# Moving the decode state's row-to-column turn in the Mamba stage from selecting matmuls in PSUM bank 2 to full transposes in bank 7

A Trainium2 kernel in raw Bass, reviewed for correctness before it was run.

## The reference

~~~python
import jax, jax.numpy as jnp
from jax import lax
import numpy as np
D_MODEL = 1024
BATCH = 1
SEQ = 256
DEPTH = 2
DEC_BATCH = 8
DEC_SEQ = 1
PAST_LEN = 1024
PAGE_SIZE = 128
N_A_LAYERS = DEPTH // 2
N_B_LAYERS = DEPTH - N_A_LAYERS
D_PLE = 256
D_FF = 2816
EPS = 1e-6
SSM_EXPAND = 2
D_INNER = SSM_EXPAND * D_MODEL
SSM_HEAD_DIM = 64
SSM_HEADS = D_INNER // SSM_HEAD_DIM
SSM_GROUPS = 8
HEADS_PER_GROUP = SSM_HEADS // SSM_GROUPS
D_STATE = 128
CONV_W = 4
CONV_DIM = D_INNER + 2 * SSM_GROUPS * D_STATE
SSD_CHUNK = 128
ATT_HEAD_DIM = 64
ATT_HEADS = D_MODEL // ATT_HEAD_DIM
ATT_KV_HEADS = 4
ATT_GROUP = ATT_HEADS // ATT_KV_HEADS
WINDOW = 128
Q_BLOCK = 128
ROPE_THETA = 10000.0
kernel_name = "yoco_mamba2_swa_sink_macaron_decoder_step"
F32 = jnp.float32
def rmsnorm(x, g):
    xf = x.astype(F32)
    y = xf * lax.rsqrt(jnp.mean(xf * xf, axis=-1, keepdims=True) + EPS)
    return (y * g.astype(F32)).astype(x.dtype)
def swiglu(x, wi, wo):
    gt, up = jnp.split(x @ wi, 2, axis=-1)
    return (jax.nn.silu(gt) * up) @ wo
def rope(x, pos):
    half = x.shape[-1] // 2
    inv = ROPE_THETA ** (-jnp.arange(half, dtype=F32) / half)
    ang = pos.astype(F32)[:, None] * inv[None, :]
    cos = jnp.cos(ang)[None, :, None, :]
    sin = jnp.sin(ang)[None, :, None, :]
    xf = x.astype(F32)
    x1, x2 = xf[..., :half], xf[..., half:]
    return jnp.concatenate([x1 * cos - x2 * sin, x2 * cos + x1 * sin], axis=-1).astype(x.dtype)
def ssd_scan(x, dt, a, bm, cm, h0):
    bsz, t_len = x.shape[:2]
    L = min(SSD_CHUNK, t_len)
    t_pad = -(-t_len // L) * L
    pad = t_pad - t_len
    if pad:
        def pw(arr):
            return jnp.pad(arr, [(0, 0), (0, pad)] + [(0, 0)] * (arr.ndim - 2))
        x, dt, bm, cm = pw(x), pw(dt), pw(bm), pw(cm)
    nc = t_pad // L
    G, E, P, N = SSM_GROUPS, HEADS_PER_GROUP, SSM_HEAD_DIM, D_STATE
    xf = x.astype(F32).reshape(bsz, nc, L, G, E, P)
    dtc = dt.astype(F32).reshape(bsz, nc, L, G, E)
    bc = bm.astype(F32).reshape(bsz, nc, L, G, N)
    cc = cm.astype(F32).reshape(bsz, nc, L, G, N)
    xdt = xf * dtc[..., None]
    cum = jnp.cumsum(dtc * a.reshape(G, E), axis=2)
    cum_t = jnp.moveaxis(cum, 2, -1)
    causal = jnp.tril(jnp.ones((L, L), dtype=bool))
    seg = cum_t[..., :, None] - cum_t[..., None, :]
    decay = jnp.exp(jnp.where(causal, seg, -jnp.inf))
    cb = jnp.einsum('bclgn,bcsgn->bcgls', cc, bc)
    y_intra = jnp.einsum('bcgels,bcsgep->bclgep', cb[:, :, :, None] * decay, xdt)
    cum_last = cum[:, :, -1]
    to_end = jnp.exp(cum_last[:, :, None] - cum)
    s_chunk = jnp.einsum('bclgn,bclgep->bcgepn', bc, xdt * to_end[..., None])
    def step(h, inp):
        s_c, dec_c = inp
        return h * dec_c[..., None, None] + s_c, h
    h_init = h0.astype(F32).reshape(bsz, G, E, P, N)
    h_last, h_in = lax.scan(step, h_init, (jnp.moveaxis(s_chunk, 1, 0), jnp.moveaxis(jnp.exp(cum_last), 1, 0)))
    h_in = jnp.moveaxis(h_in, 0, 1)
    y_inter = jnp.einsum('bclgn,bcgepn->bclgep', cc, h_in) * jnp.exp(cum)[..., None]
    y = (y_intra + y_inter).reshape(bsz, t_pad, SSM_HEADS, P)[:, :t_len]
    return y, h_last.reshape(bsz, SSM_HEADS, P, N)
def mamba2_mixer(u, w_in, conv_w, conv_b, dt_bias, a_log, d_skip, norm_g, w_out, ssm0, conv0):
    bsz, t_len, _ = u.shape
    z, xbc, dt_raw = jnp.split(u @ w_in, [D_INNER, D_INNER + CONV_DIM], axis=-1)
    xbc_full = jnp.concatenate([conv0.astype(xbc.dtype), xbc], axis=1)
    conv = conv_b + sum(xbc_full[:, k:k + t_len] * conv_w[k] for k in range(CONV_W))
    xbc_act = jax.nn.silu(conv)
    xs, bm, cm = jnp.split(xbc_act, [D_INNER, D_INNER + SSM_GROUPS * D_STATE], axis=-1)
    xs = xs.reshape(bsz, t_len, SSM_HEADS, SSM_HEAD_DIM)
    bm = bm.reshape(bsz, t_len, SSM_GROUPS, D_STATE)
    cm = cm.reshape(bsz, t_len, SSM_GROUPS, D_STATE)
    dt = jax.nn.softplus(dt_raw.astype(F32) + dt_bias.astype(F32))
    a = -jnp.exp(a_log.astype(F32))
    y, h_last = ssd_scan(xs, dt, a, bm, cm, ssm0)
    y = y + d_skip.astype(F32)[:, None] * xs.astype(F32)
    gated = y.reshape(bsz, t_len, D_INNER) * jax.nn.silu(z.astype(F32))
    gg = gated.reshape(bsz, t_len, SSM_GROUPS, D_INNER // SSM_GROUPS)
    gg = gg * lax.rsqrt(jnp.mean(gg * gg, axis=-1, keepdims=True) + EPS)
    out = (gg.reshape(bsz, t_len, D_INNER) * norm_g.astype(F32)).astype(u.dtype) @ w_out
    return out, h_last.astype(ssm0.dtype), xbc_full[:, -(CONV_W - 1):].astype(conv0.dtype)
def shared_kv(x, kv_norm, w_kv, k_norm, pos):
    bsz, t_len, _ = x.shape
    k, v = jnp.split(rmsnorm(x, kv_norm) @ w_kv, 2, axis=-1)
    k = k.reshape(bsz, t_len, ATT_KV_HEADS, ATT_HEAD_DIM)
    v = v.reshape(bsz, t_len, ATT_KV_HEADS, ATT_HEAD_DIM)
    return rope(rmsnorm(k, k_norm), pos), v
def window_attention(q, k_all, v_all, hist_valid, sinks):
    bsz, t_len = q.shape[:2]
    qb = Q_BLOCK if t_len % Q_BLOCK == 0 else t_len
    nb = t_len // qb
    kspan = qb + WINDOW
    starts = jnp.arange(nb) * qb
    kidx = starts[:, None] + jnp.arange(kspan)[None, :]
    tq = starts[:, None] + jnp.arange(qb)[None, :]
    kb = jnp.take(k_all, kidx, axis=1)
    vb = jnp.take(v_all, kidx, axis=1)
    qg = q.reshape(bsz, nb, qb, ATT_KV_HEADS, ATT_GROUP, ATT_HEAD_DIM)
    s = jnp.einsum('bnqkgd,bnskd->bnkgqs', qg, kb).astype(F32) * (ATT_HEAD_DIM ** -0.5)
    rel = (WINDOW + tq)[:, :, None] - kidx[:, None, :]
    mask = (rel >= 0) & (rel <= WINDOW)
    if not hist_valid:
        mask = mask & (kidx[:, None, :] >= WINDOW)
    s = jnp.where(mask[None, :, None, None], s, -jnp.inf)
    sink = jnp.broadcast_to(sinks.astype(F32).reshape(ATT_KV_HEADS, ATT_GROUP)[None, None, :, :, None, None], s.shape[:-1] + (1,))
    prob = jax.nn.softmax(jnp.concatenate([s, sink], axis=-1), axis=-1)[..., :-1]
    o = jnp.einsum('bnkgqs,bnskd->bnqkgd', prob.astype(vb.dtype), vb)
    return o.reshape(bsz, t_len, ATT_HEADS * ATT_HEAD_DIM)
def trunk(x, p, ssm0, conv0, k_hist, v_hist, pos0, hist_valid, w):
    bsz, t_len, _ = x.shape
    pos = pos0 + jnp.arange(t_len)
    new_ssm, new_conv = [], []
    k_all = v_all = None
    for i in range(DEPTH):
        x = x + 0.5 * swiglu(rmsnorm(x, w['ffn1_norm'][i]), w['ffn1_wi'][i], w['ffn1_wo'][i])
        h = rmsnorm(x, w['mix_norm'][i])
        if i < N_A_LAYERS:
            out, h_last, c_last = mamba2_mixer(h, w['ssm_in'][i], w['ssm_conv_w'][i], w['ssm_conv_b'][i], w['ssm_dt_bias'][i], w['ssm_a_log'][i], w['ssm_d'][i], w['ssm_norm'][i], w['ssm_out'][i], ssm0[i], conv0[i])
            new_ssm.append(h_last)
            new_conv.append(c_last)
        else:
            j = i - N_A_LAYERS
            q = (h @ w['w_q'][j]).reshape(bsz, t_len, ATT_HEADS, ATT_HEAD_DIM)
            q = rope(rmsnorm(q, w['q_norm'][j]), pos)
            out = window_attention(q, k_all, v_all, hist_valid, w['attn_sinks'][j]) @ w['w_o'][j]
        x = x + out
        x = x + 0.5 * swiglu(rmsnorm(x, w['ffn2_norm'][i]), w['ffn2_wi'][i], w['ffn2_wo'][i])
        gate = jax.nn.sigmoid(rmsnorm(x, w['ple_norm'][i]) @ w['ple_gate'][i])
        x = x + gate * (p[i] @ w['ple_proj'][i])
        if i == N_A_LAYERS - 1:
            k_new, v_new = shared_kv(x, w['kv_norm'], w['w_kv'], w['k_norm'], pos)
            k_all = jnp.concatenate([k_hist.astype(k_new.dtype), k_new], axis=1)
            v_all = jnp.concatenate([v_hist.astype(v_new.dtype), v_new], axis=1)
    return x, jnp.stack(new_ssm), jnp.stack(new_conv), k_all[:, -WINDOW:], v_all[:, -WINDOW:]
def setup_inputs(seed: int = 0) -> dict:
    key = jax.random.key(seed)
    ks = list(jax.random.split(key, 48))
    cnt = [0]
    def nk():
        cnt[0] += 1
        return ks[cnt[0] - 1]
    def nrm(shape, scale):
        return scale * jax.random.normal(nk(), shape, F32)
    def gain(shape):
        return 1.0 + nrm(shape, 0.02)
    dt0 = jnp.exp(jax.random.uniform(nk(), (N_A_LAYERS, SSM_HEADS), F32, np.log(1e-3), np.log(1e-1)))
    d = {
        'x_prompt': nrm((BATCH, SEQ, D_MODEL), 1.0),
        'x_sample': nrm((DEC_BATCH, DEC_SEQ, D_MODEL), 1.0),
        'state_ssm': nrm((N_A_LAYERS, DEC_BATCH, SSM_HEADS, SSM_HEAD_DIM, D_STATE), 0.5),
        'state_conv': nrm((N_A_LAYERS, DEC_BATCH, CONV_W - 1, CONV_DIM), 1.0),
        'cache_k': nrm((DEC_BATCH, WINDOW, ATT_KV_HEADS, ATT_HEAD_DIM), 1.0),
        'cache_v': nrm((DEC_BATCH, WINDOW, ATT_KV_HEADS, ATT_HEAD_DIM), 1.0),
        'p_prompt': nrm((DEPTH, BATCH, SEQ, D_PLE), 1.0),
        'p_sample': nrm((DEPTH, DEC_BATCH, DEC_SEQ, D_PLE), 1.0),
        'ffn1_norm': gain((DEPTH, D_MODEL)),
        'ffn1_wi': nrm((DEPTH, D_MODEL, 2 * D_FF), D_MODEL ** -0.5),
        'ffn1_wo': nrm((DEPTH, D_FF, D_MODEL), D_FF ** -0.5),
        'mix_norm': gain((DEPTH, D_MODEL)),
        'ffn2_norm': gain((DEPTH, D_MODEL)),
        'ffn2_wi': nrm((DEPTH, D_MODEL, 2 * D_FF), D_MODEL ** -0.5),
        'ffn2_wo': nrm((DEPTH, D_FF, D_MODEL), D_FF ** -0.5),
        'ple_norm': gain((DEPTH, D_MODEL)),
        'ple_gate': nrm((DEPTH, D_MODEL, D_MODEL), D_MODEL ** -0.5),
        'ple_proj': nrm((DEPTH, D_PLE, D_MODEL), D_PLE ** -0.5),
        'ssm_in': nrm((N_A_LAYERS, D_MODEL, D_INNER + CONV_DIM + SSM_HEADS), D_MODEL ** -0.5),
        'ssm_conv_w': nrm((N_A_LAYERS, CONV_W, CONV_DIM), CONV_W ** -0.5),
        'ssm_conv_b': nrm((N_A_LAYERS, CONV_DIM), 0.01),
        'ssm_dt_bias': dt0 + jnp.log(-jnp.expm1(-dt0)),
        'ssm_a_log': jnp.log(jax.random.uniform(nk(), (N_A_LAYERS, SSM_HEADS), F32, 1.0, 16.0)),
        'ssm_d': gain((N_A_LAYERS, SSM_HEADS)),
        'ssm_norm': gain((N_A_LAYERS, D_INNER)),
        'ssm_out': nrm((N_A_LAYERS, D_INNER, D_MODEL), D_INNER ** -0.5),
        'kv_norm': gain((D_MODEL,)),
        'w_kv': nrm((D_MODEL, 2 * ATT_KV_HEADS * ATT_HEAD_DIM), D_MODEL ** -0.5),
        'k_norm': gain((ATT_HEAD_DIM,)),
        'w_q': nrm((N_B_LAYERS, D_MODEL, ATT_HEADS * ATT_HEAD_DIM), D_MODEL ** -0.5),
        'q_norm': gain((N_B_LAYERS, ATT_HEAD_DIM)),
        'attn_sinks': nrm((N_B_LAYERS, ATT_HEADS), 1.0),
        'w_o': nrm((N_B_LAYERS, ATT_HEADS * ATT_HEAD_DIM, D_MODEL), (ATT_HEADS * ATT_HEAD_DIM) ** -0.5),
    }
    return d
def reference(x_prompt, x_sample, state_ssm, state_conv, cache_k, cache_v, p_prompt, p_sample,
              ffn1_norm, ffn1_wi, ffn1_wo, mix_norm, ffn2_norm, ffn2_wi, ffn2_wo,
              ple_norm, ple_gate, ple_proj,
              ssm_in, ssm_conv_w, ssm_conv_b, ssm_dt_bias, ssm_a_log, ssm_d, ssm_norm, ssm_out,
              kv_norm, w_kv, k_norm, w_q, q_norm, attn_sinks, w_o):
    w = {'ffn1_norm': ffn1_norm, 'ffn1_wi': ffn1_wi, 'ffn1_wo': ffn1_wo, 'mix_norm': mix_norm,
         'ffn2_norm': ffn2_norm, 'ffn2_wi': ffn2_wi, 'ffn2_wo': ffn2_wo,
         'ple_norm': ple_norm, 'ple_gate': ple_gate, 'ple_proj': ple_proj,
         'ssm_in': ssm_in, 'ssm_conv_w': ssm_conv_w, 'ssm_conv_b': ssm_conv_b, 'ssm_dt_bias': ssm_dt_bias,
         'ssm_a_log': ssm_a_log, 'ssm_d': ssm_d, 'ssm_norm': ssm_norm, 'ssm_out': ssm_out,
         'kv_norm': kv_norm, 'w_kv': w_kv, 'k_norm': k_norm, 'w_q': w_q, 'q_norm': q_norm,
         'attn_sinks': attn_sinks, 'w_o': w_o}
    bp = x_prompt.shape[0]
    ssm0_p = jnp.zeros((N_A_LAYERS, bp, SSM_HEADS, SSM_HEAD_DIM, D_STATE), x_prompt.dtype)
    conv0_p = jnp.zeros((N_A_LAYERS, bp, CONV_W - 1, CONV_DIM), x_prompt.dtype)
    kv0_p = jnp.zeros((bp, WINDOW, ATT_KV_HEADS, ATT_HEAD_DIM), x_prompt.dtype)
    y_prompt, ssm_p, conv_p, k_p, v_p = trunk(x_prompt, p_prompt, ssm0_p, conv0_p, kv0_p, kv0_p, 0, False, w)
    y_sample, ssm_s, conv_s, k_s, v_s = trunk(x_sample, p_sample, state_ssm, state_conv, cache_k, cache_v, PAST_LEN, True, w)
    return (y_prompt, y_sample, ssm_p, conv_p, k_p, v_p, ssm_s, conv_s, k_s, v_s)
_drawn_inputs = setup_inputs
def setup_inputs(seed=0):
    import zlib
    import numpy as np
    out = dict(_drawn_inputs(seed))
    spreads = {}
    factors = {'ffn1_norm': 4.184,
     'ffn2_norm': 7.418,
     'ple_norm': 200.0,
     'ssm_conv_b': 3.54,
     'ssm_d': 32.261,
     'ssm_norm': 4.169,
     'kv_norm': 7.723,
     'k_norm': 7.262,
     'q_norm': 34.507,
     'attn_sinks': 200.0}
    for name, (base, spread) in spreads.items():
        noise = np.random.default_rng([zlib.crc32(name.encode()), seed]).standard_normal(out[name].shape)
        drawn = base * np.exp(spread * noise) if base else spread * noise
        out[name] = __import__('jax').numpy.asarray(drawn.astype(out[name].dtype))
    for name, factor in factors.items():
        out[name] = (out[name] * factor).astype(out[name].dtype)
    return out
~~~

## The kernel before

This version passed the check below.

Parts that the change does not touch are left out, as marked.

~~~python
from contextlib import ExitStack
import numpy as np
import concourse.bass as bass
from concourse import mybir
F32 = mybir.dt.float32
F32R = mybir.dt.float32r
ACT = mybir.ActivationFunctionType
ALU = mybir.AluOpType
AX = mybir.AxisListType
P = 128
D = 1024
KT = D // P
T = 256
SEQS = 8
N = T + SEQS
FT = 2816 // P
EPS = 1e-6
HEADS = 32
XT = 16
G = 8
CT = 32
WINDOW = 128
AH = 16
RING = 4
UNIT = KT * P
HALF = UNIT // 2
WARM = 30
PAD = 16
LOW = FT * N + PAD
SCALE = 64 ** -0.5
STAGES = [("f1i0", 2 * FT), ("f1o0", FT), ("sin", 49), ("sout", XT), ("f2i0", 2 * FT), ("pp0", 2), ("f2o0", FT), ("pg0", 8),
          ("f1i1", 2 * FT), ("kv", 4), ("f1o1", FT), ("q", 8), ("pp1", 2), ("o", 8), ("f2i1", 2 * FT), ("f2o1", FT), ("pg1", 8)]
NU = sum(n for _, n in STAGES)
# ... lines 34 to 42 left out
BSTAGE = {"f1o0": 0, "sout": 1, "f2o0": 2, "f1o1": 3, "o": 4, "f2o1": 5}
NORM = {"f1i0": 0, "sin": 1, "f2i0": 2, "pg0": 3, "f1i1": 4, "q": 5, "f2i1": 6, "pg1": 7}
POOLED = ["sin", "f2i0", "pg0", "f1i1", "q", "f2i1", "pg1"]
XREADY = {"f1i0": 0, "sin": 8, "f2i0": 16, "pg0": 24, "f1i1": 32, "q": 40, "f2i1": 48, "pg1": 56}
HREADY = {"f1o0": 0, "sout": FT, "f2o0": FT + XT, "f1o1": 2 * FT + XT, "o": 3 * FT + XT, "f2o1": 3 * FT + XT + 8}
C_ID, C_TRI, C_ONE, C_BLK, C_ROT, C_COS, C_SIN, C_MASK = 0, 128, 256, 384, 512, 640, 640 + N, 640 + 2 * N
C_IND, C_SEL = C_MASK + 384, C_MASK + 388
C_EPS = C_SEL + G
C_WIN = C_EPS + 1
C_EPQ = C_WIN + 38
C_SGN = C_EPQ + 1
NC_ = C_SGN + 1
G_F1, G_MIX, G_F2, G_PLE, G_KV = 0, 16, 32, 48, 64
V_CW, V_CB, V_D, V_NG, V_ALOG, V_DTB, V_KN, V_QN, V_SINKD, V_SINK = 72, 200, 232, 248, 264, 265, 266, 267, 268, 269
V_QS = 269 + AH
NV = V_QS + 1
DT_STEPS = 10
ATANH = (0.14006083166778943, 0.14000885871391391, 0.20010764547514603, 0.33333208128558084)
Z_FIRST = [0, 1, 2]
Z_AFTER = {0: [3, 4], 1: [5], 2: [6], 3: [7], 4: [8], 5: [9], 6: [10], 7: [11, 12, 13, 14, 15]}
SIN = [("dt", 0)] + [("z", _t) for _t in Z_FIRST]
for _g in range(G):
    SIN += [("conv", 4 * _g + _k) for _k in range(4)] + [("z", _t) for _t in Z_AFTER[_g]]
CONV_TILE = [t_ for _g in range(G) for t_ in (16 + _g, 24 + _g, 2 * _g, 2 * _g + 1)]
LAST_CONV = [SIN.index(("conv", 4 * _g + 3)) for _g in range(G)]
PRE_AT = 7
CHUNK_AT = [14, 17, 21, 25, 30, 35, 41, 46]
DEC_CONV_AT = [e_ + 1 for e_ in LAST_CONV]
DEC_SILU_AT = [e_ + 2 for e_ in LAST_CONV]
DEC_PROD_AT = [14] + [e_ + 3 for e_ in LAST_CONV[1:]]
DEC_AT = [16, 19, 23, 27, 32, 37, 43, 46]
GATE_AT = [19, 22, 26, 30, 36, 46, 48, 50]
NORM_AT = [t_ + 1 for t_ in GATE_AT]
SUMS_AT = [t_ + (g_ in (1, 3, 4)) for g_, t_ in enumerate(NORM_AT)]
ROOT_AT = [SUMS_AT[3], NORM_AT[7]]
APPLY_AT = 43
SLOTS = ROOT_AT[1] + 1
SPREAD_AT = [7, 8]
# ... lines 81 to 93 left out
PAIRS = 8
Q_ROUNDS = [U0["q"] // RING, (U0["q"] + 6 + PAIRS) // RING + 1]
QUERY_BANK = [0, 1, 3, 1, 0, 1, 0, 1]
EMBED_BANK = [0, 1, 2, 1, 2, 1, 6, 5]
FIRST_EMBED_BANK = [4, 5, 6, 7] + [(A0["pp0"] + _m) % 4 for _m in range(4)]
POOL_SQUARES = 3
# ... lines 100 to 103 left out
def trunk_kernel(nc, weights, xT, g1, pT, cst, vec, convst, ssm0, kcT, vc_in, ck, cv,
                 y_out, ssm_p, conv_t, kv_p, ssm_s, conv_h, k_old, v_old, kv_new):
    dtx_rows = nc.dram_tensor("dtx_rows", (G, SEQS * 256), F32, kind="Internal").ap()
    stat_rows = nc.dram_tensor("stat_rows", (G, N), F32, kind="Internal").ap()
    with ExitStack() as ctx:
        def sb(name, shape, dt=F32):
            return ctx.enter_context(nc.sbuf_tensor(name, shape, dt))
        def sem(name):
            return ctx.enter_context(nc.semaphore(name))
# ... lines 113 to 119 left out
        with nc.sbuf_tensor("under", [P, 2 * FT * N + PAD], F32) as under:
# ... lines 121 to 124 left out
            isc = under[:, LOW + 18 * N:LOW + 18 * N + 256]
            crow = under[:, LOW + 18 * N + 256:LOW + 18 * N + 512]
            c_pad = [under[:, LOW + 18 * N + 512 + 258 * b:LOW + 18 * N + 770 + 258 * b] for b in range(2)]
            late_b5 = under[:, LOW + 14 * N:LOW + 14 * N + 2048]
# ... lines 129 to 136 left out
        with nc.sbuf_tensor("xh2", [P, KT, N], F32R) as xh2, nc.sbuf_tensor("xl2", [P, KT, N], F32R) as xl2:
# ... lines 138 to 148 left out
        bank = [ctx.enter_context(nc.psum_tensor(f"bank{b}", [P, 512], F32)) for b in range(4)]
        scores_ = ctx.enter_context(nc.psum_tensor("bank45", [P, 2, 512], F32))
        bank += [scores_[:, 0, :], scores_[:, 1, :]]
        turned = ctx.enter_context(nc.psum_tensor("bank67", [P, 2, 512], F32))
        bank += [turned[:, 0, :], turned[:, 1, :]]
        ident, tri, ones = cs[:, C_ID:C_ID + P], cs[:, C_TRI:C_TRI + P], cs[:, C_ONE:C_ONE + P]
        eps = cs[:, C_EPS:C_EPS + 1]
        blk, rot = cs[:, C_BLK:C_BLK + P], cs[:, C_ROT:C_ROT + P]
# ... lines 157 to 210 left out
        dec_sel = sem("dec_sel")
        dec_read = sem("dec_read")
        dec_y = sem("dec_y")
        dtx_tr = sem("dtx_tr")
# ... lines 215 to 299 left out
        da_bc = sb("da_bc", [P, SEQS, HEADS])
        da_d = sb("da_d", [P, XT, SEQS])
        dt_d = sb("dt_d", [P, XT, SEQS])
        dtx_d = sb("dtx_d", [P, G, SEQS, 2])
# ... lines 304 to 328 left out
        w1 = [guf[:, 576 + 16 * b:592 + 16 * b].rearrange("p (k s) -> p k s", k=2) for b in range(2)]
        w2 = [guf[:, 608 + 16 * b:624 + 16 * b].rearrange("p (k s) -> p k s", k=2) for b in range(2)]
        hwork = guf[:, 512:768].rearrange("p (k s) -> p k s", k=CT)
        st = guf[:, 768:768 + N]
# ... lines 333 to 402 left out
        def _(pe):
# ... lines 404 to 512 left out
            def key_turn():
# ... lines 514 to 517 left out
                for c in range(2):
                    for n_ in range(2):
                        mm = pe.transpose(bank[5][:, 256 * c + 128 * n_:256 * c + 128 * n_ + 128], vf[:, n_, 128 * c:128 * c + 128], ident)
                mm.then_inc(v_tr, 1)
            def turn(t):
# ... lines 523 to 558 left out
            def transposes(t):
# ... lines 560 to 564 left out
                for b in range(2):
                    for n_ in range(3):
                        mm = pe.transpose(bank[6 + b][:, 128 * n_:128 * n_ + 128], probs[t % 2][:, b, 128 * n_:128 * n_ + 128], ident)
                mm.then_inc(p_tr, 1)
            def weighted_sum(t):
# ... lines 570 to 584 left out
            def decode_scores():
# ... lines 586 to 588 left out
                for q in range(SEQS):
                    for kp in range(2):
                        c_ = 512 * kp + 64 * q
                        pe.matmul(bank[0][64 * kp:64 * kp + 64, 0:128], spread_q[:, c_:c_ + 64], kc[:, kp, q, :], start=q == 0, stop=q == SEQS - 1)
                pe.wait_ge(dec_d, 1)
                pe.matmul(bank[0][:, 128:129], prod, ones[:, 0:1], start=True, stop=True).then_inc(dec_p, 1)
            def decode_turn():
                pe.wait_ge(dec_d, 2)
                pe.transpose(bank[0][:, 256:384], dP[:, 0:128], ident)
                pe.matmul(bank[0][:, 384:512], ones, dgP, start=True, stop=True).then_inc(dec_p, 1)
            def decode_values(kp):
                pe.wait_ge(dec_d, 3)
                for q in range(SEQS):
                    for b in range(2):
                        c_ = 32 * kp + 4 * q
                        r_ = 64 * kp + 32 * b + 4 * q
                        mm = pe.matmul(bank[0][64 * b:64 * b + 64, c_:c_ + 4], vc[:, q, 64 * (2 * kp + b):64 * (2 * kp + b) + 64],
                                       pTd[:, r_:r_ + 4], start=True, stop=True)
                if kp == 1:
# ... lines 608 to 660 left out
                    unit_b(stage, u, s, j, after, range(8), False, h0_ + j + 1)
                pe.wait_ge(lo_ready, U0[stage] + n)
                pe.wait_ge(hl_ready, h0_ + n)
                for m in range(KT):
                    for j in (n - 2, n - 1):
                        mm = split_products(bank[m][:, 0:N], (U0[stage] + j) % RING, m, hh[:, j, :], hl[:, j, :], False, j == n - 1)
                    if m < KT - 1:
                        mm.then_inc(b_done, 1)
                mm.then_inc(unit_used, 2)
            def embed(stage, layer):
                pe.wait_ge(pl_ready, layer + 1)
                for j in range(2):
                    u, _, s = unit(U0[stage], 0, j)
                    pe.wait_ge(lo_ready, u + 1)
                    for m in range(4):
                        if j == 0:
                            if m == 1:
                                pe.wait_ge(dtx_row, 1)
                            pe.wait_ge(a_free, A0[stage] + 1)
                        else:
                            pe.wait_ge(a_free, A0[stage] + m + 1)
                        for k in range(2):
                            mm = split_products(bank[FIRST_EMBED_BANK[4 * j + m]][:, 0:N], s, 2 * m + k, ph[:, k, :], pl[:, k, :], k == 0, k == 1)
                        mm.then_inc(unit_used if m == 3 else pj_done, 1)
            def embed_piece(n):
                j, m = n // 4, n % 4
                pe.wait_ge(pl_ready, 2)
                pe.wait_ge(lo_ready, U0["pp1"] + j + 1)
                if n < 2:
                    pe.wait_ge(a_free, A0["q"] + 7 + n + 4)
                elif n == 2:
                    pe.wait_ge(m_ready, PAIRS)
                elif n < 6:
                    pe.wait_ge(a_free, A0["pp1"] + n - 2 + 1 + 4)
                elif n == 6:
                    pe.wait_ge(p_read, PAIRS - 1)
                else:
                    pe.wait_ge(s_exp, PAIRS)
                for k in range(2):
                    mm = split_products(bank[EMBED_BANK[n]][:, 0:N], (U0["pp1"] + j) % RING, 2 * m + k, ph[:, k, :], pl[:, k, :], k == 0, k == 1)
                mm.then_inc(unit_used if m == 3 else pj_done, 1)
            def chunk_in(k):
                g, c = k // 2, k % 2
                r = slice(128 * c, 128 * c + 128)
                if c == 0:
                    pe.wait_ge(conv_act, 4 * g + 4)
                if k > 0:
                    pe.wait_ge(ssd_read, k)
                    pe.wait_ge(ssd_cb, k)
                pe.matmul(bank[4][:, 0:128], xact[:, 16 + g, r], xact[:, 24 + g, r], start=True, stop=True)
                pe.transpose(bank[4][:, 128:256], xact[:, 16 + g, r], ident)
                pe.transpose(bank[4][:, 256:384], xact[:, 2 * g, r], ident)
                pe.transpose(bank[4][:, 384:512], xact[:, 2 * g + 1, r], ident).then_inc(ssd_in, 1)
                pe.wait_ge(ssd_sel, k + 1)
                diff = bank[5][:, 0:512]
                if k == 0:
                    pe.wait_ge(pre_const, 1)
                    pe.matmul(diff, ident_r, mask_r.unsqueeze(1).to_broadcast([P, 4, P]), start=True, stop=False, skip_group_check=True)
                else:
                    pe.wait_ge(mask_set, k)
                pe.matmul(diff, diffLg[k % 2], diffR[c], start=False, stop=True, skip_group_check=True).then_inc(ssd_diff, 1)
            def chunk_out(k):
                g, c = k // 2, k % 2
                yb = bank[6]
                pe.wait_ge(ssd_mm, k + 1)
                if k == 0:
                    pe.wait_ge(pre_a, 3)
                if g >= 1 and c == 0:
                    pe.wait_ge(ssd_y, g)
                for h in range(4):
                    pe.matmul(yb[64 * (h % 2):64 * (h % 2) + 64, 256 * (h // 2) + 128 * c:256 * (h // 2) + 128 * c + 128],
                              xdt[k % 2][:, 64 * h:64 * h + 64], Dm[k % 2][:, 128 * h:128 * h + 128],
                              start=h < 2, stop=c == 0, skip_group_check=True)
                if k > 0:
                    pe.wait_ge(ssd_carry, k)
                mm = pe.matmul(bank[3][:, 0:256], cbb[k % 2][:, 128:256], xte[k % 2], start=True, stop=True)
                if c == 1:
                    mm = pe.matmul(bank[3][:, 256:512], xact[:, 24 + g, 128:256], h1, start=True, stop=True)
                mm.then_inc(ssd_part, 1)
            def add_inter(g):
                pe.wait_ge(ssd_isc, g + 1)
                for n_ in range(2):
                    mm = pe.matmul(bank[6][:, 256 * n_ + 128:256 * n_ + 256], isc[:, 128 * n_:128 * n_ + 128], ident,
                                   start=False, stop=True, skip_group_check=True)
                mm.then_inc(ssd_tr, 1)
            def decode_rows(g):
                pe.wait_ge(h0_landed[H0_BUF[g]], 16 * h0_turn(g))
                pe.wait_ge(dec_act, g + 1)
                if g > 0:
                    pe.wait_ge(dec_copied, g)
                else:
                    pe.wait_ge(pre_a, 3)
                for q in range(SEQS):
                    mm = pe.matmul(bank[7][32 * (q % 4):32 * (q % 4) + 32, 0:256], c_pad[g % 2][:, 32 * q:32 * q + 32],
                                   h0buf[H0_BUF[g]][:, 256 * q:256 * q + 256], start=q < 4, stop=q >= 4)
                mm.then_inc(h0_used, 1)
            def decode_columns(g):
                pe.wait_ge(dec_copied, g + 1)
                pe.wait_ge(dec_prod, g + 1)
                if g > 0:
                    pe.wait_ge(dec_read, g)
                if DEC_AT[g] + 1 > NORM_AT[3]:
                    pe.wait_ge(gated_std, 1)
                c_ = N + 24 * g
                for t in range(2):
                    pe.matmul(bank[2][:, c_ + 8 * t:c_ + 8 * t + 8], crow[:, 128 * t:128 * t + 128],
                              ident.rearrange("p (j w) -> p w j", w=32)[:, 0:2, :], start=True, stop=True)
                pe.matmul(bank[2][:, c_ + 16:c_ + 24], ones, bc_d[:, g, :], start=True, stop=True).then_inc(dec_sel, 1)
            def norm_sums(g):
                if g < G - 1:
                    pe.wait_ge(gated_pair, g + 1)
                else:
                    pe.wait_ge(gated_sq, G)
                pe.wait_ge(dec_read, [d_ + 1 < SUMS_AT[g] for d_ in DEC_AT].count(True))
                if g >= 4:
                    pe.wait_ge(gated_std, 1)
                rows = bank[2][32 * (g % 4):32 * (g % 4) + 32, 0:N]
                tiles = 1 if g < G - 1 else 2
                for k in range(tiles):
                    mm = pe.matmul(rows, ones[:, 0:32], gsq[:, k, :], start=k == 0, stop=k == tiles - 1)
                mm.then_inc(gated_sum, 1)
            def sin_unit(j):
                u, _, s = unit(U0["sin"], 0, j)
                out = bank[sin_bank(j)]
                pe.wait_ge(lo_ready, u + 1)
                if j < 7:
                    pe.wait_ge(b_free, sin_bank(j) + 1)
                else:
                    pe.wait_ge(a_free, A0["sin"] + (j - 2 if j < 9 else j + 3))
                for k in range(KT):
                    mm = split_products(out[:, 0:N], s, k, xh[:, k, :], xl[:, k, :], k == 0, k == KT - 1)
                mm.then_inc(unit_used, 1)
            def pre_tokens():
                pe.wait_ge(dt_a_step, 6)
                pe.transpose(bank[4][:, 0:64], dd[:, 0:128], ident[0:64, 0:64])
                pe.transpose(bank[4][:, 64:128], dd[:, 128:256], ident[0:64, 0:64]).then_inc(pre_p, 1)
            def pre_sums():
                pe.wait_ge(pre_d, 1)
                for c in range(2):
                    dta = da4[c][:, 0:HEADS]
                    pe.matmul(bank[5][:, 64 * c:64 * c + 32], tri, dta, start=True, stop=True)
                    pe.matmul(bank[5][:, 64 * c + 32:64 * c + 64], ones, dta, start=True, stop=True)
                    mm = pe.matmul(bank[2][:, 128 * c:128 * c + 128], da4[c], tri, start=True, stop=True)
                mm.then_inc(pre_p, 1)
                pe.wait_ge(pre_d, 2)
                pe.matmul(bank[7][:, 0:256], ones[32:64, :], dgl[32:64], start=True, stop=True)
                pe.matmul(bank[6][:, 0:256], ones[0:32, :], dgl[0:32], start=True, stop=True).then_inc(pre_p, 1)
            def dtx_rows_out():
                pe.wait_ge(b_free, 8 * 1 + 6)
                pe.wait_ge(dec_prod, G)
                pe.transpose(bank[5][:, 0:P], dtx_d[:, :, :, :].rearrange("p g s t -> p (g s t)"), ident).then_inc(dtx_tr, 1)
            warm_up()
            ffn_in("f1i0", None)
            stage_b("f1o0", FT, "sin")
            for s_ in range(len(SIN)):
                if s_ == 1:
                    unit_pair("sin", 0)
                elif s_ > 1:
                    sin_unit(s_)
                if s_ == PRE_AT:
                    pre_tokens()
                if s_ == PRE_AT + 3:
                    pre_sums()
                for g in range(G):
                    if s_ == CHUNK_AT[g] + 3:
                        add_inter(g)
                if s_ in DEC_AT:
                    decode_rows(DEC_AT.index(s_))
                for g in range(G):
                    if s_ == CHUNK_AT[g]:
                        chunk_in(2 * g)
                    if s_ == CHUNK_AT[g] + 1:
                        chunk_in(2 * g + 1)
                        chunk_out(2 * g)
                    if s_ == CHUNK_AT[g] + 2:
                        chunk_out(2 * g + 1)
                if s_ in SUMS_AT:
                    norm_sums(SUMS_AT.index(s_))
                if s_ - 1 in DEC_AT:
                    decode_columns(DEC_AT.index(s_ - 1))
            pe.wait_ge(ssd_read, 2 * G)
            pe.wait_ge(ssd_exp, 2 * G)
            sout_part(0, (4, 5, 7))
            add_inter(G - 1)
            pe.wait_ge(a_free, A0["f2i0"] + 4)
            sout_part(0, (1, 0))
            sout_part(1, (4, 5))
            norm_sums(G - 2)
            sout_part(1, (7, 1, 0))
            pe.wait_ge(ssd_carry, 2 * G)
            sout_part(0, (3,))
            pe.wait_ge(ssd_y, G)
            sout_part(0, (6,))
            norm_sums(G - 1)
            sout_part(1, (3, 6))
            sout_part(2, (4, 5, 7, 1, 0, 3, 6))
            pe.wait_ge(gated_std, 2)
# ... lines 858 to 915 left out
        def _(act):
# ... lines 917 to 1105 left out
            def copy_rows(g):
                act.wait_ge(h0_used, g + 1)
                if g > 0:
                    act.wait_ge(dec_sel, g)
                act.activation(crow, bank[7][:, 0:256], ACT.Copy).then_inc(dec_copied, 1)
            def high_z(t):
                act.wait_ge(gn_ready, t + 1)
# ... lines 1113 to 1124 left out
            for s_ in range(SLOTS):
# ... lines 1126 to 1165 left out
                if s_ == PRE_AT + 5:
# ... lines 1167 to 1172 left out
                    for b in range(2):
                        hs = slice(64 * b, 64 * b + 64)
                        spread = lambda ps: ps[hs, 0:256].rearrange("p (s k b) -> p b k s", s=SEQS, b=2)[:, b]
                        act.activation(da_d[hs, :, :], spread(bank[6]), ACT.Exp)
                        ins = act.activation(dt_d[hs, :, :], spread(bank[7]), ACT.Copy)
                    ins.then_inc(pre_a, 1)
# ... lines 1179 to 1277 left out
            act.activation(vtok, bank[5][:, :].rearrange("p (c n) -> p c n", c=2), ACT.Copy).then_inc(v_tok, 1)
            act.activation(ident_r, ident, ACT.Copy)
            act.activation(mask_all, mask, ACT.Copy).then_inc(mask_ready, 1)
            ahead("q", 0, 0)
# ... lines 1282 to 1324 left out
        def _(dve):
# ... lines 1326 to 1508 left out
            for m in range(POOL_SQUARES + 1, KT):
                dve.wait_ge(sq_ready, m - POOL_SQUARES + 1)
                link(dve, dve_step, steps, dve.tensor_tensor(rest, rest, sq3[:, m, :], ALU.add))
            dve.wait_ge(first_part, 1)
            dve.tensor_tensor(sq3[:, 0, :], sq3[:, 0, :], rest, ALU.add).then_inc(first_sum, 1)
            low_unit(*unit(0, 0, 3))
            ffn_in("f1i0", "f1o0", 0)
            ahead_all("f1o0", FT)
            add_b("f1o0", FT, 0.5, G_MIX, "sin")
            dve.memset(xraw[:, :, 0:3], 0.0)
            t_, e_, m_, r_, q_, s2_, a_ = (xact[:, 8 + k, 0:66] for k in range(7))
            n_dt = [0]
            def dt_step(ins):
                link(dve, dt_d_step, n_dt, ins)
            def dt_take():
                dve.wait_ge(unit_used, U0["sin"] + 1 + RING)
                for q in range(4):
                    r, c = slice(32 * q, 32 * q + 32), slice(66 * q, 66 * q + 66)
                    ins = dve.tensor_tensor(t_[r], bank[0][r, c], rstd[r, c], ALU.mult)
                ins.then_inc(a_free, 1)
            def dt_series(ks):
                for k in ks:
                    dt_step(dve.scalar_tensor_tensor(out=a_, in0=a_, scalar=k, in1=s2_, op0=ALU.add, op1=ALU.mult))
            def dt_start():
                dve.wait_ge(dt_a_step, 5)
                dt_step(dve.reciprocal(r_, r_))
                dt_step(dve.tensor_tensor(q_, e_, r_, ALU.mult))
                dt_step(dve.tensor_tensor(s2_, q_, q_, ALU.mult))
                dt_step(dve.tensor_scalar(a_, s2_, ATANH[0], None, ALU.mult))
            def dt_end():
                dt_step(dve.scalar_tensor_tensor(out=a_, in0=a_, scalar=1.0, in1=q_, op0=ALU.add, op1=ALU.mult))
                dt_step(dve.scalar_tensor_tensor(out=a_, in0=a_, scalar=2.0, in1=m_, op0=ALU.mult, op1=ALU.add))
                dt_step(dve.tensor_scalar(t_, a_, avec[:, :], -1.0, ALU.mult, ALU.mult))
                assert n_dt[0] == DT_STEPS
            def conv_in(s_, c):
                if c >= 4:
                    dve.wait_ge(tail_copied, c - 3)
                take(xraw[:, c % 4, 3:3 + N], "sin", s_)
            def conv_taps(c):
                out, xr = xact[:, CONV_TILE[c], 0:T], xraw[:, c % 4, :]
                dve.wait_ge(conv_first, c + 1)
                for k in range(3):
                    if k > 0:
                        dve.wait_ge(conv_sum, 3 * c + k)
                    dve.scalar_tensor_tensor(out=out, in0=xr[:, k:k + T], scalar=vs[:, V_CW + CT * k + c:V_CW + CT * k + c + 1], in1=out,
                                             op0=ALU.mult, op1=ALU.add).then_inc(conv_sum, 1)
            def z_take(s_, t):
                if t == 8:
                    dve.wait_ge(hist_ready, 1)
                    dve.wait_ge(conv_out, 16)
                take(zs[:, t, :], "sin", s_)
            def pre_tokens():
                dve.wait_ge(pre_p, 1)
                for c in range(2):
                    dve.tensor_copy(dtT[c], bank[4][:, 64 * c + 32:64 * c + 64])
                    ins = dve.tensor_copy(da4[c].rearrange("p (k h) -> p k h", k=4), bank[4][:, 64 * c:64 * c + 32].unsqueeze(1).to_broadcast([P, 4, HEADS]))
                ins.then_inc(pre_d, 1)
                for k in (0, 32):
                    ins = dve.tensor_tensor(dgl[k:k + 32], ident[k:k + 32, k:k + 32].unsqueeze(1).to_broadcast([32, SEQS, HEADS]),
                                            dd[k:k + 32, T:N].unsqueeze(2).to_broadcast([32, SEQS, HEADS]), ALU.mult)
                ins.then_inc(pre_d, 1)
            def pre_sums():
                dve.wait_ge(pre_p, 2)
                cum_ps = bank[5][:, 0:128].rearrange("p (c k h) -> p c k h", c=2, k=2)
                dve.tensor_copy(tok[:, :, 0, :], cum_ps[:, :, 0, :])
                link(dve, dve_step, steps, dve.tensor_copy(tok[:, :, 2, :], cum_ps[:, :, 1, :]))
                dve.tensor_tensor(tok[:, :, 1, :], tok[:, :, 2, :], tok[:, :, 0, :], ALU.subtract).then_inc(pre_d, 1)
                dve.wait_ge(pre_a, 1)
                for k in (32, 96):
                    ins = dve.tensor_tensor(cum4[k:k + 32], bank[2][k:k + 32, 0:256], cum4[k:k + 32].bitcast(F32), ALU.subtract)
                link(dve, dve_step, steps, ins)
            def pre_diff(c):
                R = diffR[c].rearrange("p (k l) -> p k l", k=4)
                ind = lambda n0, n1: cs[n0:n1, C_IND:C_IND + 4].unsqueeze(2).to_broadcast([n1 - n0, 4, P])
                cum_ = cum4[:, P * c:P * c + P].bitcast(F32)
                dve.tensor_tensor(R[0:64], cum_[0:64].unsqueeze(1).to_broadcast([64, 4, P]), ind(0, 64), ALU.mult)
                ins = dve.tensor_scalar(diffL[c][64:128], cum_[64:128], -1.0, None, ALU.mult)
                ins.then_inc(pre_d, 1)
            def pre_decode():
                dve.wait_ge(pre_a, 2)
                dve.tensor_tensor(tok[:, :, 1, :], tok[:, :, 1, :], small[:, N:N + 64].rearrange("p (c h) -> p c h", c=2), ALU.mult).then_inc(tok_ready, 1)
            def decode_read(g):
                dve.wait_ge(dec_sel, g + 1)
                if g == 0:
                    dve.wait_ge(pre_a, 3)
                if g >= 2:
                    dve.wait_ge(dec_y, g - 1)
                c_ = N + 24 * g
                dve.tensor_tensor(w1[g % 2], bank[2][:, c_ + 16:c_ + 24].unsqueeze(1).to_broadcast([P, 2, SEQS]),
                                  dtx_d[:, g].rearrange("p s t -> p t s"), ALU.mult)
                dve.tensor_tensor(w2[g % 2], bank[2][:, c_:c_ + 16].rearrange("p (k s) -> p k s", k=2), da_d[:, 2 * g:2 * g + 2, :], ALU.mult).then_inc(dec_read, 1)
            def by_head(a):
                return a.rearrange("p (h w) -> p h w", h=4)
            def heads(a):
                return a.unsqueeze(2).to_broadcast([P, 4, 64])
            def chunk_in(k):
                g, c = k // 2, k % 2
                dve.wait_ge(ssd_cb, k + 1)
                if k == 0:
                    dve.wait_ge(tok_ready, 1)
                if k >= 2:
                    dve.wait_ge(ssd_part, k - 1)
                dve.tensor_tensor(by_head(xdt[k % 2]), by_head(bank[4][:, 256:512]), heads(dtT[c][:, 4 * g:4 * g + 4]), ALU.mult)
                dve.tensor_tensor(by_head(xte[k % 2]), by_head(bank[4][:, 256:512]), heads(tok[:, c, 1, 4 * g:4 * g + 4]), ALU.mult).then_inc(ssd_read, 1)
            def carry(k):
                g, c = k // 2, k % 2
                dve.wait_ge(ssd_part, k + 1)
                if c == 0:
                    dve.tensor_copy(h1, bank[3][:, 0:256]).then_inc(ssd_carry, 1)
                    return
                if g > 0:
                    dve.wait_ge(ssd_tr, g)
                dve.tensor_tensor(by_head(isc), by_head(bank[3][:, 256:512]), heads(tok[:, 1, 0, 4 * g:4 * g + 4]), ALU.mult).then_inc(ssd_isc, 1)
                link(dve, dve_step, steps, dve.tensor_tensor(by_head(h1), by_head(h1), heads(tok[:, 1, 2, 4 * g:4 * g + 4]), ALU.mult))
                if g >= 2:
                    dve.wait_ge(st_out[g % 2], 16 * (g // 2))
                dve.tensor_tensor(state[:, g % 2, :], h1, bank[3][:, 0:256], ALU.add).then_inc(ssd_carry, 1)
            def decay(k):
                dve.wait_ge(ssd_exp, k + 1)
                dve.tensor_tensor(by_head(Dm[k % 2]), by_head(Dm[k % 2]), cbb[k % 2][:, 0:128].unsqueeze(1).to_broadcast([P, 4, P]), ALU.mult).then_inc(ssd_mm, 1)
            def finish(g):
                dve.wait_ge(ssd_tr, g + 1)
                for n_ in range(2):
                    xt_ = xact[:, 2 * g + n_, 0:T]
                    ins = dve.scalar_tensor_tensor(out=xt_, in0=xt_, scalar=vs[:, V_D + 2 * g + n_:V_D + 2 * g + n_ + 1],
                                                   in1=bank[6][:, 256 * n_:256 * n_ + 256], op0=ALU.mult, op1=ALU.add)
                ins.then_inc(ssd_y, 1)
            def low_z(t):
                dve.wait_ge(hh_ready, HREADY["sout"] + t + 1)
                dve.tensor_tensor(hl[:, t, :], zs[:, t, :], hh[:, t, :].bitcast(F32), ALU.subtract).then_inc(hl_ready, 1)
            def gate(g):
                dve.wait_ge(z_silu, 2 * g + 2)
                dve.wait_ge(dec_y, g + 1)
                dve.wait_ge(ssd_y, g + 1)
                dve.tensor_tensor(zs[:, 2 * g:2 * g + 2, :], zs[:, 2 * g:2 * g + 2, :], xact[:, 2 * g:2 * g + 2, :], ALU.mult).then_inc(gated, 1)
            def invert_stats(b):
                dve.wait_ge(gated_std, b + 1)
                dve.reciprocal(st, st).then_inc(stat_ready, 1)
            def normed(t):
                dve.scalar_tensor_tensor(out=zs[:, t, :], in0=zs[:, t, :], scalar=vs[:, V_NG + t:V_NG + t + 1],
                                         in1=xact[:, t // 2 * 2, :], op0=ALU.mult, op1=ALU.mult).then_inc(gn_ready, 1)
            for s_ in range(SLOTS):
                kind, i = SIN[s_] if s_ < len(SIN) else ("", 0)
                last, li = SIN[s_ - 1] if 0 < s_ <= len(SIN) else ("", 0)
                if kind == "dt":
                    row_factor("sin")
                    dt_take()
                    ahead("sin", 0, 0)
                if kind == "conv":
                    conv_in(s_, i)
                if kind == "z":
                    z_take(s_, i)
                if s_ - 2 in DEC_AT:
                    decode_read(DEC_AT.index(s_ - 2))
                if last == "conv":
                    conv_taps(li)
                chunks = s_ == CHUNK_AT[0] - 1 or s_ in CHUNK_AT[1:] or s_ - 1 in CHUNK_AT or s_ - 2 in CHUNK_AT
                if 0 < s_ < len(SIN) and not chunks:
                    ahead("sin", 0, s_)
                if s_ == 1:
                    dt_start()
                if s_ == 2:
                    dt_series(ATANH[1:])
                if s_ == 3:
                    dt_end()
                if s_ == PRE_AT + 1:
                    pre_tokens()
                if s_ == PRE_AT + 3:
                    pre_sums()
                if s_ == PRE_AT + 4:
                    pre_diff(0)
                    pre_diff(1)
                if s_ == PRE_AT + 6:
                    pre_decode()
                if s_ in GATE_AT[:G - 1]:
                    gate(GATE_AT.index(s_))
                for g in range(G - 1):
                    if s_ == CHUNK_AT[g] + 3:
                        finish(g)
                for g in range(G):
                    if s_ == (CHUNK_AT[g] if g > 0 else CHUNK_AT[0] - 1):
# ... lines 1690 to 1763 left out
            def decode_prob():
# ... lines 1765 to 1767 left out
                link(dve, dve_step, steps, dve.tensor_scalar(dP, dP, dm[:, 4:5], None, ALU.mult))
                dve.tensor_scalar(dgP, ident, dP[:, 128:129], None, ALU.mult).then_inc(dec_d, 1)
            def maxima(t):
                p = t % 2
# ... lines 1772 to 1844 left out
        def _(pool):
# ... lines 1846 to 1882 left out
            pool.wait_ge(hist_ready, 1)
            pool.tensor_copy(ident_r, ident)
            link(pool, pool_step, steps, pool.tensor_scalar(mask_r, tri, -1.0, 1e30, ALU.add, ALU.mult))
            for c in range(2):
# ... lines 1887 to 1908 left out
            def dec_outputs(g):
                tiles = slice(2 * g, 2 * g + 2)
                pool.wait_ge(dec_read, g + 1)
                link(pool, pool_step, steps, pool.tensor_tensor(t1d[:, tiles, :], t1d[:, tiles, :], w1[g % 2], ALU.add))
                pool.tensor_tensor(xact[:, tiles, T:N], t1d[:, tiles, :], w2[g % 2], ALU.add).then_inc(dec_y, 1)
            def pair_squares(g):
                pool.wait_ge(gated_sq, g + 1)
# ... lines 1916 to 2035 left out
            def spread_queries(kp):
                pool.wait_ge(roped, 4 * kp + 4)
                for b in range(2):
                    c_ = 512 * kp + 32 * b
                    ins = pool.tensor_scalar(spread_q[:, c_:c_ + 68 * SEQS].rearrange("p (s w) -> p s w", w=68)[:, :, 0:4],
                                             qf[:, 4 * kp:4 * kp + 4, T:N].rearrange("p i s -> p s i"), blk[:, 64 * b:64 * b + 1], None, ALU.mult)
                ins.then_inc(dec_q, 1)
# ... lines 2043 to 2104 left out
def kernel(**inputs):
# ... lines 2106 to 2111 left out
    weights = np.concatenate([
        ffn_units(a["ffn1_wi"][0]), in_b(a["ffn1_wo"][0]),
        in_a(np.tile(ssm_in[:, 6144:6176], (1, 4))), *[(conv_units[CONV_TILE[i]] if kind == "conv" else z_units[i])[None] for kind, i in SIN[1:]],
# ... lines 2115 to 2128 left out
    v += [np.tile(a["ssm_a_log"][0], 4)[:, None], np.tile(a["ssm_dt_bias"][0], 4)[:, None]]
    v += [np.tile(a["k_norm"], 2)[:, None], np.tile(a["q_norm"][0], 2)[:, None]]
# ... lines 2131 to 2133 left out
    v += [np.tile(a["q_norm"][0].reshape(2, 32)[::-1].reshape(64), 2)[:, None]]
# ... lines 2135 to 2146 left out
    ins = {k: nc.dram_tensor(k, v_.shape, mybir.dt.from_np(v_.dtype), kind="ExternalInput").ap() for k, v_ in arrays.items()}
    shapes = {"y": (P, KT, N), "ssm_p": (P, 2048), "conv_t": (P, CT, 3 + SEQS), "kv_p": (2, P, 2, 128), "ssm_s": (G, P, 2048),
              "conv_h": (P, CT, 2, SEQS), "k_old": (SEQS, WINDOW - 1, 256), "v_old": (SEQS, WINDOW - 1, 256), "kv_new": (2, P, 2, SEQS)}
    outs = {k: nc.dram_tensor("out_" + k, s, F32, kind="ExternalOutput").ap() for k, s in shapes.items()}
# ... lines 2151 to 2168 left out
~~~

## The change

For each of the eight SSM groups, the decode path computes `C·h0` rows for eight sequences in bank 7, copies them to `crow`, and needs them as columns. The change replaces the two selecting matmuls into bank 2 with two fp32 `pe.transpose` calls into the unused upper half of bank 7. DVE then picks the eight useful columns per tile with a strided read while multiplying by `da_d`. A `dec_read` wait is added to `decode_rows` because bank 7 now has a DVE reader too.

~~~diff
--- before.py
+++ after.py
@@ -747,8 +747,9 @@
                 pe.wait_ge(h0_landed[H0_BUF[g]], 16 * h0_turn(g))
                 pe.wait_ge(dec_act, g + 1)
                 if g > 0:
                     pe.wait_ge(dec_copied, g)
+                    pe.wait_ge(dec_read, g)
                 else:
                     pe.wait_ge(pre_a, 3)
                 for q in range(SEQS):
                     mm = pe.matmul(bank[7][32 * (q % 4):32 * (q % 4) + 32, 0:256], c_pad[g % 2][:, 32 * q:32 * q + 32],
@@ -762,10 +763,9 @@
                 if DEC_AT[g] + 1 > NORM_AT[3]:
                     pe.wait_ge(gated_std, 1)
                 c_ = N + 24 * g
                 for t in range(2):
-                    pe.matmul(bank[2][:, c_ + 8 * t:c_ + 8 * t + 8], crow[:, 128 * t:128 * t + 128],
-                              ident.rearrange("p (j w) -> p w j", w=32)[:, 0:2, :], start=True, stop=True)
+                    pe.transpose(bank[7][:, 256 + 128 * t:384 + 128 * t], crow[:, 128 * t:128 * t + 128], ident)
                 pe.matmul(bank[2][:, c_ + 16:c_ + 24], ones, bc_d[:, g, :], start=True, stop=True).then_inc(dec_sel, 1)
             def norm_sums(g):
                 if g < G - 1:
                     pe.wait_ge(gated_pair, g + 1)
@@ -1595,9 +1595,10 @@
                     dve.wait_ge(dec_y, g - 1)
                 c_ = N + 24 * g
                 dve.tensor_tensor(w1[g % 2], bank[2][:, c_ + 16:c_ + 24].unsqueeze(1).to_broadcast([P, 2, SEQS]),
                                   dtx_d[:, g].rearrange("p s t -> p t s"), ALU.mult)
-                dve.tensor_tensor(w2[g % 2], bank[2][:, c_:c_ + 16].rearrange("p (k s) -> p k s", k=2), da_d[:, 2 * g:2 * g + 2, :], ALU.mult).then_inc(dec_read, 1)
+                dve.tensor_tensor(w2[g % 2].rearrange("p k (i j) -> p k i j", i=2), bank[7][:, 256:512].rearrange("p (k j w) -> p k w j", k=2, w=32)[:, :, 0:2, :],
+                                  da_d[:, 2 * g:2 * g + 2, :].rearrange("p k (i j) -> p k i j", i=2), ALU.mult).then_inc(dec_read, 1)
             def by_head(a):
                 return a.rearrange("p (h w) -> p h w", h=4)
             def heads(a):
                 return a.unsqueeze(2).to_broadcast([P, 4, 64])
~~~

## The check

The check is the build for the chip, then a run in the instruction-level simulator with its race detector on. The run must end, and the outputs must be finite and agree with the reference within bounds. The ways it can end:

A. it passes
B. a data race: two accesses to the same memory (SBUF, PSUM or DRAM) that nothing orders, a PSUM bank conflict among them
C. a semaphore race: a wait that different increments can meet, or an increment or clear that is not ordered with a wait and can change what the wait sees
D. deadlock or hang: instructions wait on each other for ever, whether the build finds the cycle, the simulator stops, or the run times out
E. NaN or inf turns up in an output or on the way
F. wrong values: finite, but they differ from the reference by more than the check allows
G. a read of memory that was never written or still holds another tile's data, or an access out of bounds
H. the build refuses the kernel: no space, an operand or instruction that the hardware rules do not allow, or a check of the builder such as low-precision accumulation
I. the chip stops the program with an error

## The review, before the run

**Layout.** `decode_rows` puts sequence q in row group `32 * (q % 4)`. The old selector `"p (j w) -> p w j"` with `[:, 0:2, :]` took partition 32j+w as sequence 4w+j. The transpose puts that partition at column 256+128k+32j+w. The new read `"p (k j w) -> p k w j"`, cut to w in 0:2, gives order (k, w, j). `w2` and `da_d` split s as `(i j)` with i=2, so s=4i+j. The values match.

**Operand rules.** The read has three free dims, [128,2], [1,2] and [32,4], which fits the 3-D patterns of a tensor-tensor instruction. Only one input is in PSUM. `crow`, `ident` and the output are fp32 [128,128]. Safe.

**Uninitialised data.** The 32-column stationary slices write all 128 rows of bank 7, and `crow` is fully copied. The old matmul also summed over every row, so no new byte is consumed. Safe.

**Accumulation bits.** The transposes' start flag clears bits in bank 7 only after all eight `decode_rows` matmuls have closed their groups. The next `decode_rows` starts afresh in each quadrant. Safe.

**`crow`.** ACT rewrites it after `act.wait_ge(dec_sel, g)`. `dec_sel` is raised by the last matmul of `decode_columns`, issued after both transposes. Safe.

**Bank 7 inside the loop.**
- PE transposes against ACT's `copy_rows`: ordered by `pe.wait_ge(dec_copied, g + 1)`.
- PE `decode_rows(g)` against DVE's read of group g-1: ordered by the added `pe.wait_ge(dec_read, g)`.
- ACT `copy_rows(g)` against that DVE read: ordered through `h0_used`, which follows the same wait.
- `pre_sums` and its ACT reader: closed by `pre_a` 3.

**Deadlock.** `decode_rows(g)` at PE slot 19, 23, 27, 32, 37, 43, 46 needs DVE slot 18, 21, 25, 29, 34, 39, 45. Each DVE slot is earlier than its PE slot, and the visible DVE work up to it needs only earlier PE slots. Counts are one `dec_read` per group, 8 in all. Safe.

**Bank 7 after the loop: least trust.** The last transposes run at PE slot 47. DVE reads them in `decode_read(7)` at slot 48 (`DEC_AT[7]` = 46, plus 2), after `z_take` of item 48. PE finishes slot 48 and runs `pe.wait_ge(ssd_read, 2 * G)`, `pe.wait_ge(ssd_exp, 2 * G)`, then `sout_part(0, (4, 5, 7))`.

The last call writes the projection output into bank 7, presumably columns 0:264 like every N-wide product here. DVE reads columns 256 and 257 for k=0, j=0, so the bytes overlap as well as the bank. In the old version bank 7's last reader was ACT's `copy_rows(7)`, already covered by `dec_copied`. The new last reader is DVE, and the change adds no wait here.

The first visible wait for `dec_read` 8 is in `norm_sums(G - 2)`: `SUMS_AT[6]` = 49, so all eight `DEC_AT` entries count. It comes after `sout_part(0, (4, 5, 7))`. `norm_sums(5)` at slot 47 asks for only 7. The wait `a_free >= A0["f2i0"] + 4`, which would cover the slot-48 take, is also placed afterwards.

What could still order the pair is indirect. `chunk_out(15)` waits `ssd_mm` 16, raised by DVE's `decay(15)`. If that sits in DVE slot 48, it follows `decode_read(7)` and closes the hole. If it sits in slot 47, beside `chunk_in(15)`, it does not. Slot 47 is the better fit, because PE needs the result right after `sin_unit(48)`; the late `a_free` wait points the same way. `hl_ready` for tile 0 likely comes from around slot 44 (`APPLY_AT` = 43), and the low half of sout unit 0 from about slot 45. Neither visibly follows `decode_read(7)`. The DVE slot body is not shown in full, so this rests on inference.

**Numerics.** Picking by identity and transposing carry the same fp32 values.

Chances: A 0.31, B 0.58, C 0.01, D 0.03, E 0.01, F 0.02, G 0.01, H 0.03, I 0.00.
Forecast: B

## The result

The version failed with a data race.

~~~text
PsumBankConflict: PSUM bank conflict (core 0): DVE READ(bank67) and the earlier PE WRITE(bank67) both use PSUM bank 7, partitions 0-31, and nothing orders them: the earlier instruction is PE instruction #3088 and engine DVE is only synchronized with PE instructions through #3073. Two engines may not access one 2048-byte PSUM bank within the same 32-partition quadrant at the same time, reads included and whether or not their bytes overlap (here partitions 0-127 on PE and 0-127 on DVE): the bank is one single-ported RAM per partition and the hardware does not arbitrate. On trn2 the NEFF runs to completion and NRT reports TRAINIUM_NC_ERROR_TYPE_PSUM_COLLISION (NRT_EXEC_COMPLETED_WITH_ERR, code 1004), a colliding read can return corrupted data and a colliding Activation or DVE write is mostly dropped; measured for every pairing of a PE write, an Activation read or write and a DVE read or write in one block, clean across quadrants and across banks. Order the two with a semaphore wait, or put them on different banks. (neuron-cc's scheduler fences such pairs, in a pass concourse does not run; Tile serializes the accesses to each PSUM bank.)
Prior Instruction I-2622 :  PE Matmult out=[dt.float32@bank67_set+512:[[1024, 128], [1, 264]]] in=[dt.float32r@hh_set:[[5808, 128], [1, 264]], dt.float32r@wlo_set+3968:[[4096, 128], [1, 128]]] start_tensor_calc=False stop_tensor_calc=False tile_size=(128, 128) tile_position=(0, 0) 
Current Instruction I-9171 : DVE TensorTensor out=[dt.float32@gu_set+624:[[1056, 128], [1, 16]]] in=[dt.float32@bank67_set+768:[[1024, 128], [128, 2], [1, 2], [32, 4]], dt.float32@da_d_set+112:[[128, 128], [1, 16]]] op=AluOpType.mult  update:S[dec_read]++1
~~~

## The repair

A later version passed the same check. Against the failing version:

~~~diff
--- before.py
+++ after.py
@@ -834,20 +834,22 @@
                         chunk_out(2 * g)
                     if s_ == CHUNK_AT[g] + 2:
                         chunk_out(2 * g + 1)
                 if s_ in SUMS_AT:
                     norm_sums(SUMS_AT.index(s_))
                 if s_ - 1 in DEC_AT:
                     decode_columns(DEC_AT.index(s_ - 1))
             pe.wait_ge(ssd_read, 2 * G)
             pe.wait_ge(ssd_exp, 2 * G)
-            sout_part(0, (4, 5, 7))
+            sout_part(0, (4, 5))
             add_inter(G - 1)
+            pe.wait_ge(dec_read, G)
+            sout_part(0, (7,))
             pe.wait_ge(a_free, A0["f2i0"] + 4)
             sout_part(0, (1, 0))
             sout_part(1, (4, 5))
             norm_sums(G - 2)
             sout_part(1, (7, 1, 0))
             pe.wait_ge(ssd_carry, 2 * G)
             sout_part(0, (3,))
             pe.wait_ge(ssd_y, G)
             sout_part(0, (6,))
~~~

## Why

**The fault.** The change gives PSUM bank 7 a new last reader and does not protect it at the end of the loop. `decode_columns` now writes `bank[7][:, 256 + 128 * t:384 + 128 * t]`, and DVE reads `bank[7][:, 256:512]` in `decode_read`. Before the change, bank 7's last reader in this phase was ACT's `copy_rows`. PE waits for it with `pe.wait_ge(dec_copied, g + 1)`.

The added `pe.wait_ge(dec_read, g)` in `decode_rows` protects the DVE read of group g-1 from the rows of group g. There is no `decode_rows` after group 7, so the last read has no such guard. The next PE writer of bank 7 is `sout_part(0, (4, 5, 7))`.

**Matching the message.**
- The DVE instruction reads `da_d_set+112`. The operand is `da_d[:, 2 * g:2 * g + 2, :]`, which starts at 16g, so g = 7. Its output `gu_set+624` is `w2[1]`, and its input `bank67_set+768` is bank 7 from column 256.
- The PE instruction writes `bank67_set+512`, 264 columns, which is bank 7, columns 0 to 263. Its weight offset 3968 is 3·1024 + 896, so ring slot 3 and m = 7.
- `U0["sout"]` is 44 + 22 + 49 = 115, and 115 % 4 = 3. The `hh_set` offset is 0, so j = 0. This is output tile 7 of sout unit 0.

**Order of events.** PE issues the last transposes at slot 47 and raises `dec_sel`. At slot 48 it runs `sin_unit(48)` and `chunk_out(15)`. It then passes `pe.wait_ge(ssd_read, 2 * G)` and `pe.wait_ge(ssd_exp, 2 * G)` and enters `sout_part(0, (4, 5, 7))`. None of these waits asks for `dec_read` 8.

DVE runs `decode_read(7)` at its slot 48, after that slot's `z_take`. The first printed PE wait for `dec_read` 8 is in `norm_sums(G - 2)`, further down. In the run the PE write came first and the DVE read second, with nothing that orders them.

The run also rules out the indirect path through `decay(15)`. `chunk_out(15)` waits for `ssd_mm` 16, so if DVE's `decay(15)` followed `decode_read(7)`, PE could not have written first.

The ranges overlap in columns 256 to 263. DVE picks columns 256 + 128k + 32j + w with w in {0, 1}, so columns 256 and 257 of the first tile are hit. Those are sequences 0 and 4 of tile 14.

**The repair.** A line that cures it is `pe.wait_ge(dec_read, G)` before `sout_part(0, (7,))`. `dec_read` rises once per group, on the instruction that does the bank 7 read, so the value 8 means the last read is finished. PE's later writes of bank 7 follow in program order. This is a real ordering and does not merely silence the checker.

Taking 7 out of `sout_part(0, (4, 5, 7))` and placing it after `add_inter(G - 1)` lets PE do work on other banks before it waits. The ordering itself does not need that. Placing the wait before the unsplit call looks sufficient too (not run).

**Not settled.** The message says DVE is synchronised with PE through #3073, and which instruction that is cannot be told for certain. The checker reports one pair, so the output error is not shown.

## On a chip

Yes: by the Trainium skill's page "PSUM — Partial Sum Buffer", a PE write and a VectorE read that meet in one bank and quadrant raise `PSUM_COLLISION`, and the colliding read mostly returns wrong data. By the code, harm does not need the same cycle: if the projection lands first, columns 256 and 257 hold its partial sums, and the decode result for sequences 0 and 4 is wrong. Whether the timing on a chip would expose it was not run.

## The review in hindsight

The review chose B and named the pair the tool reported. The deciding step was to follow bank 7 past the end of the loop: "The new last reader is DVE, and the change adds no wait here." It backed this with slot numbers for the last transposes and the last read, and with the place of `sout_part(0, (4, 5, 7))` right after slot 48. It also showed by the `SUMS_AT` count that the first wait for `dec_read` 8 comes too late.

It treated `decay(15)` as the main path that could still order the two and leaned towards slot 47 from indirect signs; it also weighed `hl_ready` and the low half of sout unit 0. The run confirms that `decay(15)` does not follow the read. The `a_free` wait, which the review says "would cover the slot-48 take", served as a sign of where `decay(15)` sits. By the review's own account that take precedes `decode_read(7)` on DVE, so the wait would not order the read wherever it stood.

## What to carry to other kernels

When a change moves a buffer's last reader to another engine, look up the next writer of that buffer after the loop, as well as the next trip. A guard of the form "trip g waits for trip g-1" never covers the last trip, so check that the first writer of the following stage is ordered after the last read, for example by a wait for the full count. Work by PSUM bank: a wait that protected the old bank may come too late for the new one, so trace which wait, ahead of the new bank's next writer, follows the new read.
